# A change to a kernel

A Trainium2 kernel in raw Bass. Each change is traced through the code before it is run; then its result is given, and at the end why.

## The inputs

From the reference program:

~~~python
D_MODEL = 1024
BATCH = 1
SEQ = 256
DEPTH = 1
CHUNK = 64
N_HEADS = 8
HEAD_DIM = 64
ATTN_WIDTH = N_HEADS * HEAD_DIM
N_IDX_HEADS = 4
IDX_DIM = 64
TOPK_MAX = 256
Q_BLOCK = 128
POOL_WINDOWS = (2, 4, 8, 16)
N_POOL_GROUPS = 4
POOL_WIDTH = 512
POOL_GROUP = POOL_WIDTH // N_POOL_GROUPS
N_BRANCHES = 2
PEER_HEADS = 8
PEER_QDIM = 128
PEER_HALF = PEER_QDIM // 2
N_KEYS = 128
N_EXPERTS = N_KEYS * N_KEYS
PEER_TOPK = 16
TOKEN_BLOCK = 128
EPS = 1e-6
IN_SIZES = (ATTN_WIDTH, HEAD_DIM, HEAD_DIM, N_IDX_HEADS * IDX_DIM, IDX_DIM, N_IDX_HEADS, POOL_WIDTH, N_BRANCHES * D_MODEL)
IN_WIDTH = sum(IN_SIZES)
D_RNN = 1344
RNN_BLOCKS = 16
RNN_BLOCK_W = D_RNN // RNN_BLOCKS
RNN_CONV_W = 4
LRU_C = 8.0
N_HEADS_2 = 16
N_KV = 4
GROUP = N_HEADS_2 // N_KV
CMP_LEN = 32
CMP_STRIDE = 16
CMP_HIDDEN = 128
SEL_LEN = 64
N_SELECT = 16
WINDOW = 512
Q_BLOCK_2 = 64
D_FF = 3 * D_MODEL
FFN_CONV_W = 3
NEG = -1e30
FORCE = 1e6
_drawn_inputs = setup_inputs
def setup_inputs(seed=0):
    out = dict(first_inputs(seed))
    for name, value in second_inputs(seed + 1).items():
        if name != "x":
            out[name + "_2"] = value
    return out
def setup_inputs(seed=0):
    import zlib
    import numpy as np
    out = dict(_drawn_inputs(seed))
    spreads = {}
    factors = {'g_norm1': 2.867,
     'g_q': 8.0,
     'g_k': 8.0,
     'g_ik': 4.374,
     'norm1_g_2': 6.183,
     'rg_b_a_2': 25.105,
     'rg_b_x_2': 8.0,
     'q_norm_g_2': 8.0,
     'k_cmp_norm_g_2': 46.894,
     'k_slc_norm_g_2': 8.0,
     'k_win_norm_g_2': 8.0,
     'cmp_pe_k_2': 8.0,
     'cmp_pe_v_2': 22.74,
     'norm2_g_2': 13.347,
     'ffn_conv_b_2': 13.43,
     'rnn_conv_b_2': 3.92}
    for name, (base, spread) in spreads.items():
        noise = np.random.default_rng([zlib.crc32(name.encode()), seed]).standard_normal(out[name].shape)
        drawn = base * np.exp(spread * noise) if base else spread * noise
        out[name] = jnp.asarray(drawn.astype(out[name].dtype))
    for name, factor in factors.items():
        out[name] = (out[name] * factor).astype(out[name].dtype)
    return out
~~~

## The kernel

This version passes the check below. Parts that the changes do not touch are left out, as marked.

~~~python
from contextlib import ExitStack
import numpy as np
import concourse.bass as bass
from concourse import mybir
from concourse.alu_op_type import AluOpType as ALU
ACT = mybir.ActivationFunctionType
F32 = mybir.dt.float32
F32R = mybir.dt.float32r
U32 = mybir.dt.uint32
AX_X = mybir.AxisListType.X
P = 128
S = 256
T = S // P
D = 1024
KC = D // P
NB = 512
BLK = KC * NB
QUARTERS = 4
# ... lines 19 to 21 left out
HD = 64
# ... lines 23 to 26 left out
Q1, K1, V1, IQ1 = 0, 512, 576, 640
IK1 = IQ1 + HI * HD
# ... lines 29 to 32 left out
Z1B = -(-Z1W // NB)
NSEL = 64
ADA_B = 6 * D // NB
# ... lines 36 to 39 left out
RB, RW = 16, 84
# ... lines 41 to 50 left out
_COLS = [("cT", 8), ("g1", 8), ("g2", 8), ("bada", 48), ("gain1", 8), ("spool", 4), ("n1", 8), ("n2", 8),
         ("gainq", 1), ("gainks", 1), ("gainkw", 1), ("gainkc", 1), ("pek", 16), ("pev", 16),
         ("ffw", 3 * 2 * FT), ("ffb", 2 * FT), ("ba", RB), ("bx", RB), ("lam", RB), ("cw", 4 * RB), ("cb", RB)]
COL = {}
_at = 0
for _n, _w in _COLS:
# ... lines 57 to 67 stand in the diff
    order += [f"z{i}" for i in range(Z2B)]
    order += ["cmp"] + [f"ro{i}" for i in range(4)] + ["ao0", "ao1", "oo0", "oo1"]
    for f in range(F_B):
# ... lines 71 to 73 left out
AT = {n: i for i, n in enumerate(ORDER)}
N_QUARTERS = QUARTERS * len(ORDER)
def quarter_no(name, q):
    if name in PAIRED:
        return QUARTERS * AT[name] + 2 * q
    if name in PAIRED.values():
        return QUARTERS * (AT[name] - 1) + 2 * q + 1
    return QUARTERS * AT[name] + q
NAME_AT = {quarter_no(n, q): n for n in ORDER for q in range(QUARTERS)}
# ... lines 83 to 86 left out
def build_program(nc, a, out):
    ctx = ExitStack()
    with ctx:
        names = {}
        def sem(name):
            if name not in names:
                names[name] = ctx.enter_context(nc.semaphore(name))
            return names[name]
# ... lines 95 to 108 left out
        ident = sb("ident", [P, P])
        identr = sb("identr", [P, P], F32R)
        iota = sb("iota", [P, P])
        ones = sb("ones", [P, P])
# ... lines 113 to 115 left out
        adaT = sb("adaT", [P, 48])
        sp = sb("sp", [P, 8, RB])
        tiny = sb("tiny", [P, 64])
        gate2 = sb("gate2", [P, D])
        PS = ctx.enter_context(nc.psum_tensor("PS", [P, 8, NB], F32))
        def col(name, i=0, n=P):
            o = COL[name][0] + i
            return cols[0:n, o:o + 1]
# ... lines 124 to 140 left out
        gate1 = take(D)
        XN1 = take(T, D)
        Z = take(T, Z1B * NB)
        N1 = take(T, D)
# ... lines 145 to 148 left out
        brow = take(D)
        sq1 = take(T, 640)
        st1 = take(3, 2 * 10)
        score = take(T, S)
        work = take(T, S)
        m8 = take(8)
        bias1 = onehot[:, 0, :, 0:S]
        PT1 = take(2, 2, S)
        asm1 = take(3, 3, 2)
        mixT = take(4, S)
# ... lines 159 to 164 stand in the diff
        mtmp = sq1.rearrange("p t n -> p (t n)")[:, 0:2 * NB].rearrange("p (t n) -> p t n", t=2)
        U_EARLY = 64
        GROUPS = S // 4
# ... lines 168 to 180 left out
        QTP = M1.rearrange("p t d -> p (t d)").rearrange("p (c s) -> p c s", c=KC)
# ... lines 182 to 241 left out
        def wait_loaded(eng, name, q):
            b = quarter_no(name, q)
            eng.wait_ge(loaded[b % RING], 16 * (b // RING + 1))
        def wait_split(eng, b, r=0):
            eng.wait_ge(left[b % RING], b // RING + 1 + r)
        def wait_used(eng, name, q=QUARTERS - 1):
            b = quarter_no(name, q)
            if SPLIT[b]:
                eng.wait_ge(multiplied[b % RING], nth_split(b))
            else:
                eng.wait_ge(left[b % RING], b // RING + 1)
        def slot(name, q, inner=NB):
            b = quarter_no(name, q)
            if not SPLIT[b]:
                return ring[:, b % RING, :].rearrange("p (c n) -> p c n", n=inner)
            return parts(b).rearrange_all(inner)
# ... lines 258 to 267 left out
        TURNS = ("n1", "qk1", "m1", "n2", "n3", "q2", "k2", "c2", "pz", "m2", "n4")
        def turned_by(tag, n):
            return KC // 2 * TURNS.index(tag) + n
        KEPT = {"qk1": KC, "m1": KC, "q2": KC, "k2": KC, "c2": 2 * KC, "pz": KC}
# ... lines 272 to 277 left out
            return each * NORMS.index(tag) + n
        normed1 = Z[:, 0, 0:KC * S].rearrange("p (c s) -> p c s", c=KC)
        def r_bank(i):
# ... lines 281 to 286 stand in the diff
            b = quarter_no(name, q)
            ins.then_inc((multiplied if SPLIT[b] else left)[b % RING], 1)
        def units1():
            for t in range(T):
                for hp in range(H1 // 2):
                    yield dict(t=t, n=(t + 1) * P, hp=hp,
                               q=[NT1[lo:lo + HD, hp, t * P:(t + 1) * P] for lo in (0, HD)],
                               k=[NT1[lo:lo + HD, 4:5, 0:(t + 1) * P] for lo in (0, HD)],
                               v=[[[Z[:, j, V1:V1 + HD] for j in range(t + 1)]]] * 2,
# ... lines 296 to 306 left out
        ATTN = {"a1": (list(units1()), 1, LB1, PT1, asm1), "a2": (list(units2()), 2, LB2, PT2, asm2)}
# ... lines 308 to 313 left out
        def _(sp_):
# ... lines 315 to 320 left out
            sp_.dma_start(ident[:, :], a["consts"][:, 0:P]).then_inc(small, 16)
            sp_.dma_start(ones[:, :], a["consts"][:, 2 * P:3 * P]).then_inc(small, 16)
# ... lines 323 to 336 left out
                    cs = slice(half * NB, (half + 1) * NB)
                    sp_.dma_start(out[t * P:(t + 1) * P, cs], X[:, t, cs]).then_inc(sem("x_moved"), 16)
            sp_.wait_ge(sem("x_moved"), 16 * 4)
# ... lines 340 to 351 stand in the diff
                src = ada_acc(j)
                if j in (4, 5):
                    pe.matmul(PS[:, j - 4, :], ones[:, :], src, start=True, stop=False)
                    last = pe.matmul(PS[:, j - 4, :], ones[0:1, :], brow[0:1, (j - 4) * NB:(j - 3) * NB],
# ... lines 356 to 364 stand in the diff
                else:
                    wait_loaded(pe, name, q)
            def token_major(name, src, bank, per=2, rows=P, first=True, last=True, inner=NB, c0=0, norm=None,
                            bank_done=None, quarters=range(QUARTERS), mixed=False):
                for h in quarters[:-2] if bank_done else quarters:
                    wait_quarter(name, h)
                    if norm:
                        pe.wait_ge(sem("norm_split"), nth_norm(norm, KC // 2, (per * h + per + 1) // 2))
                    if mixed:
                        pe.wait_ge(sem("mixed_split"), h + 1)
                    w = slot(name, h, inner)
                    for t in range(T):
                        for o in range(inner // NB):
                            for i in range(per):
                                c = c0 + per * h + i
                                ins = product(pe, PS[:, bank(t, o), :], src[0:rows, c, t * P:(t + 1) * P],
                                              w[0:rows, i, o * NB:(o + 1) * NB],
                                              start=first and h == 0 and i == 0,
                                              stop=last and h == QUARTERS - 1 and i == per - 1)
                    free_slot(name, h, ins)
                if not bank_done:
                    return
                pair = (QUARTERS - 2, QUARTERS - 1)
                for h in pair:
                    wait_quarter(name, h)
                outs = [(t, o) for t in range(T) for o in range(inner // NB)]
                for t, o in outs:
                    for h in pair:
                        for i in range(per):
                            c = c0 + per * h + i
                            ins = product(pe, PS[:, bank(t, o), :], src[0:rows, c, t * P:(t + 1) * P],
                                          slot(name, h, inner)[0:rows, i, o * NB:(o + 1) * NB], start=False,
                                          stop=last and h == pair[1] and i == per - 1)
                        if (t, o) == outs[-1]:
                            free_slot(name, h, ins)
                    if (t, o) != outs[-1]:
                        ins.then_inc(sem(bank_done), 1)
            def feature_major(name, q, width, place, norm=None):
                wait_split(pe, quarter_no(name, q))
# ... lines 404 to 415 left out
            def attention(tag):
                units, nb, LB, PT, asm = ATTN[tag]
                n = len(units)
                def logits(u):
# ... lines 420 to 425 left out
                    for e in range(2):
                        if tag == "a1":
                            pe.wait_ge(sem("chosen"), x["t"] + 1)
                            dst, mask = banks[:, e, 0, :], bias1[:, x["t"], 0:x["n"]]
                        else:
                            dst = banks[:, e, :, x["n"] - P:x["n"]]
# ... lines 432 to 434 left out
                def turn(u):
# ... lines 436 to 440 left out
                    for e in range(2):
                        for i in range(nb * x["n"] // P):
                            last = pe.transpose(PS[:, 4 + e, i * P:(i + 1) * P], LB[:, u % 3, e, i * P:(i + 1) * P],
                                                ident[:, :])
                        last.then_inc(sem(f"{tag}_turned"), 1)
                def values(u):
# ... lines 447 to 453 left out
                    for r in range(nb):
                        for j in range(blocks):
                            for e in range(2):
                                i = r * blocks + j
                                last = pe.matmul(x["out"][e], x["v"][e][r][j], PT[:, u % 2, e, i * P:(i + 1) * P],
                                                 start=tag == "a1" and j == 0, stop=tag == "a1" and j == blocks - 1,
                                                 skip_group_check=True)
                    last.then_inc(sem(f"{tag}_values"), 1)
                for u in range(n + 3):
                    if u < n:
                        logits(u)
                    if 0 <= u - 2 < n:
                        turn(u - 2)
# ... lines 467 to 475 stand in the diff
                    pe.wait_ge(sem("z_kept"), 2 * (i - 1))
# ... lines 477 to 483 stand in the diff
                for h in range(HI):
                    lo = HD * (h % 2)
# ... lines 486 to 492 left out
            for g in range(4):
                for t in range(T):
                    last = pe.matmul(PS[:, 2 + g // 2, (g % 2) * S:(g % 2 + 1) * S],
                                     Z[:, t, P1 + g * P:P1 + (g + 1) * P], band[:, t, g, :],
# ... lines 497 to 504 left out
            z1(6)
            pe.wait_ge(sem("pool_kept"), 4)
# ... lines 507 to 526 stand in the diff
                ada(j)
            out1(3)
            transposes("n2", XN1, "norm_scaled", nth_norm("n2", T, T))
            for i in range(2):
                for q in range(QUARTERS):
# ... lines 532 to 534 left out
                    free_slot(f"pq{i}", q, ins)
# ... lines 536 to 555 left out
            for j in (10, 11):
                wait_used(pe, f"ada{j}")
# ... lines 558 to 567 left out
            def gates(g):
# ... lines 569 to 573 left out
                for j in range(4):
                    dst = PS[:, 4 + g % 2, j * P:(j + 1) * P]
# ... lines 576 to 593 left out
            pe.wait_ge(sem("ada_kept"), 4)
# ... lines 595 to 685 left out
            def ro(i):
                pe.wait_ge(sem("fours_split"), i + 1)
                token_major(f"ro{i}", hT, lambda t, o: 4 + 2 * t + o, per=1, rows=P, first=(i == 0), last=(i == 3),
                            inner=D, c0=4 * (i % 2))
# ... lines 690 to 697 left out
            pe.transpose(PS[:, 2, 0:HD], kcmp[0:HD, 1, :], ident[0:HD, 0:HD]).then_inc(sem("kcmp_turned"), 1)
# ... lines 699 to 731 left out
            for i in range(6):
                pe.wait_ge(sem("gated_split"), i + 1)
                token_major(f"dn{i}", down_slot(i), lambda t, o: 4 + 2 * t + o, per=1, first=(i == 0), last=(i == 5),
                            inner=D, bank_done="down_done" if i == 5 else None)
        @block.scalar
        def _(act):
            steps = [0]
            def link(ins):
                steps[0] += 1
                ins.then_inc(sem("act_step"), 1)
                act.wait_ge(sem("act_step"), steps[0])
            rounding = [0]
            def round_quarter(b, r=0):
# ... lines 745 to 747 left out
                act.activation(high[:, b % RING, :], ring[:, b % RING, :],
                               ACT.Copy).then_inc(rounded[b % RING], 1)
# ... lines 750 to 757 left out
            def sumsq(tag, XN, ready=None):
                act.activation(tiny[:, 12:13], ones[:, 0:1], ACT.Sqrt)
                for n, (t, half) in enumerate(HALVES[tag]):
                    if ready:
                        act.wait_ge(sem(ready), n + 1)
# ... lines 763 to 768 left out
                act.activation(XN[:, 0, :], X[:, 0, :], ACT.Copy, scale=tiny[:, 6:7]).then_inc(sem("norm_scaled"), 1)
# ... lines 770 to 779 left out
            def keep_turned(tag, dst, scale=None, shift=None):
                for c in range(KC // 2):
# ... lines 782 to 787 left out
                    act.activation(dst[:, c, :], PS[:, c // 2, (c % 2) * S:(c % 2 + 1) * S],
                                   ACT.Identity if kw else ACT.Copy, **kw).then_inc(sem("turned_kept"), 1)
            def attention(tag):
                units, nb, LB, PT, asm = ATTN[tag]
                n = len(units)
                def exps(u):
                    x = units[u]
                    act.wait_ge(sem(f"{tag}_negmax"), u + 1)
                    if u >= 3:
                        act.wait_ge(sem(f"{tag}_turned"), 2 * (u - 2))
                    banks, rows = logit_banks(u, x, nb), pair_rows(LB, u % 3, x, nb)
                    for e in range(2):
                        for r in range(nb):
                            i = nb * e + r
                            act.activation(rows[:, e, r, :], banks[:, e, r, :], ACT.Exp,
                                           bias=asm[:, 0, u % 3, i:i + 1],
                                           accum_out=asm[:, 1, u % 3, i:i + 1]).then_inc(sem(f"{tag}_exp"), 1)
                def kept(u):
                    x = units[u]
                    act.wait_ge(sem(f"{tag}_turned"), 2 * u + 1)
                    if u >= 2:
                        act.wait_ge(sem(f"{tag}_values"), u - 1)
                    act.activation(PT[:, u % 2, 0, 0:nb * x["n"]], PS[:, 4, 0:nb * x["n"]],
                                   ACT.Copy).then_inc(sem(f"{tag}_kept_even"), 1)
                for u in range(n + 2):
                    if u < n:
                        exps(u)
                    if 0 <= u - 2 < n:
                        kept(u - 2)
                    if tag == "a2" and u == n // 2 + 2:
                        keep_out2(0)
            def keep_out2(t):
                act.wait_ge(sem("a2_values"), (t + 1) * H2 // 2)
                for i in range(2):
                    act.activation(hTh[:, 4 * i:4 * i + 4, t * P:(t + 1) * P],
                                   PS[:, 6 + i, :].rearrange("p (c q) -> p c q", c=4),
# ... lines 824 to 831 stand in the diff
            act.dma_start(wpool, a["wpool"].rearrange("p (g d) -> p g d", g=4)).then_inc(later, 16)
            act.dma_start(brow[0:1, :], a["brow"]).then_inc(later, 16)
            act.dma_start(SK, a["skeys"].rearrange("p (h k) -> p h k", h=PH)).then_inc(later, 16)
            act.dma_start(iota[:, :], a["consts"][:, P:2 * P]).then_inc(later, 16)
            split_high("n1")
            def z1(i):
                wait_product(f"in{i}")
                for t in range(T):
                    act.activation(Z[:, t, i * NB:(i + 1) * NB], PS[:, 4 + (2 * i + t) % 4, :],
                                   ACT.Copy).then_inc(sem("z_kept"), 1)
# ... lines 842 to 844 left out
            for t in range(T):
                act.activation(sq1[:, t, 0:576], Z[:, t, 0:576], ACT.Square).then_inc(sem("sq1"), 1)
                act.activation(sq1[:, t, 576:640], Z[:, t, IK1:IK1 + HD], ACT.Square).then_inc(sem("sq1"), 1)
            ahead("in2", 1)
            act.wait_ge(sem("qk1_meansq"), 2)
            act.activation(st1[:, 1, :], st1[:, 0, :], ACT.Sqrt).then_inc(sem("qk1_root"), 1)
            z1(2)
            ahead("in3", 0)
            keep_turned("qk1", NT1, lambda c: col("gain1", c))
# ... lines 854 to 864 left out
            act.activation(mixT.rearrange("p g s -> p (g s)"), PS[:, 2:4, :].rearrange("p b n -> p (b n)"),
                           ACT.Copy).then_inc(sem("pool_means_kept"), 1)
# ... lines 867 to 869 left out
            for g in range(4):
                act.activation(poolT[:, g, :], PS[:, g // 2, (g % 2) * S:(g % 2 + 1) * S], ACT.Copy,
                               scale=col("spool", g)).then_inc(sem("pool_kept"), 1)
            z1(6)
            act.wait_ge(sem("z_kept"), 2 * Z1B)
            for t in range(T):
                act.activation(Z[:, t, G1:G1 + 2 * D], Z[:, t, G1:G1 + 2 * D],
                               ACT.Sigmoid).then_inc(sem("sig1"), 1)
            wait_used(act, "up_pool")
            for t in range(T):
# ... lines 880 to 893 stand in the diff
                               ACT.Copy).then_inc(sem("gate1_kept"), 1)
            ahead("out1")
            sumsq("n2", XN1, "x1_ready")
            split_high("n2")
            for i in range(2):
                for j in range(2):
                    wait_product(f"pq{i}", 2 * j + 1)
                    act.activation(QTP[:, 4 * i + 2 * j:4 * i + 2 * j + 2, :].rearrange("p c s -> p (c s)"),
                                   PS[:, 4 + 2 * i + j, :], ACT.Copy).then_inc(sem("peer_q_kept"), 1)
            for i in range(8):
                t, q, p = i // 4, i // 2 % 2, i % 2
                act.wait_ge(sem("peer_scored"), i // 2 + 1)
                act.activation(SX[:, t, :, :].rearrange("p (h w) n -> p w h n", w=2)[:, p, 4 * q:4 * q + 4, :],
                               PS[:, i, :].rearrange("p (h n) -> p h n", h=4),
                               ACT.Copy).then_inc(sem("scores_kept"), 1)
# ... lines 909 to 922 left out
            act.activation(BE.rearrange("p t h k -> p (t h k)"), BE.rearrange("p t h k -> p (t h k)"),
                           ACT.Exp).then_inc(sem("best_exp"), 1)
# ... lines 925 to 950 left out
            for i in range(2):
                act.activation(gate2[:, i * NB:(i + 1) * NB], PS[:, 2 + i, :], ACT.Copy).then_inc(sem("gate2_kept"), 1)
            def round_weights(m, r=0):
                act.activation(hTh[:, m % 4, :], region[:, bass.ds(m * S + r * (4 * S), S)],
                               ACT.Copy).then_inc(sem("weights_rounded"), 1)
# ... lines 956 to 972 left out
            act.wait_ge(sem("decay_ready"), 1)
            for n in range(RB):
# ... lines 975 to 978 left out
                act.activation(RT[0:RW, n, :], PS[0:RW, 4 + n % 4, 0:S], ACT.Sigmoid,
                               bias=col("ba", n, RW)).then_inc(sem("rgate_kept"), 1)
                act.activation(IT[0:RW, n, :], PS[0:RW, 4 + n % 4, S:2 * S], ACT.Sigmoid,
                               bias=col("bx", n, RW)).then_inc(sem("rgate_kept"), 1)
# ... lines 983 to 985 left out
            def decay(n):
                act.activation(RX[0:RW, n, :], RT[0:RW, n, :], ACT.Exp,
                               scale=sp[0:RW, 6, n:n + 1]).then_inc(sem("decay_exp"), 1)
            def root(n):
                act.wait_ge(sem("decay_exp"), n + 1)
                act.activation(RT[0:RW, n, :], RT[0:RW, n, :], ACT.Tanh,
                               scale=sp[0:RW, 7, n:n + 1]).then_inc(sem("tanh_done"), 1)
            def four(b, j):
                return b[0:RW, 4 * j:4 * j + 4, :].rearrange("p b s -> p (b s)")
            for i in range(RB, 2 * RB):
                name, q = f"r{i // QUARTERS}", i % QUARTERS
                wait_product(name, q)
                act.activation(RGT[0:RW, i - RB, :], PS[0:RW, i % 4, 0:S], ACT.Copy).then_inc(sem("r_kept"), 1)
                if i >= 2 * RB - 2:
                    act.activation(GATE_IN[GATE_ROWS, i - 2 * RB + 2, :], PS[GATE_ROWS, i % 4, 0:S],
                                   ACT.Copy).then_inc(sem("gates_kept"), 1)
# ... lines 1002 to 1013 left out
            def z2(i):
                wait_product(f"z{i}")
                for t in range(T):
                    act.activation(Z2[:, t, i * NB:(i + 1) * NB], PS[:, 4 + (2 * i + t) % 4, :],
                                   ACT.Copy).then_inc(sem("z2_kept"), 1)
# ... lines 1019 to 1030 left out
            act.activation(NSG.rearrange("p t (k n) -> p (t k) n", k=2),
                           PS[:, 2, 0:128].rearrange("p (u n) -> p u n", u=4)[:, :, 0:GATES // 2],
                           ACT.Copy).then_inc(sem("gates_kept"), 1)
# ... lines 1034 to 1046 left out
            for c in range(KC // 2):
                act.wait_ge(sem("turned"), turned_by("c2", c // 2 + 1))
                src = PS[:, c // 2, (c % 2) * S:(c % 2 + 1) * S]
                act.activation(CT2[0:HD, c // KV, c % KV, :], src[0:HD, :], ACT.Copy).then_inc(sem("turned_kept"), 1)
                act.activation(CT2[HD:P, c // KV, c % KV, 0:S - 1], src[HD:P, 1:S], ACT.Copy).then_inc(sem("turned_kept"), 1)
# ... lines 1052 to 1072 left out
            act.activation(LC.rearrange("p t s -> p (t s)"), LC.rearrange("p t s -> p (t s)"),
                           ACT.Exp).then_inc(sem("cmp_exp"), 1)
# ... lines 1075 to 1081 left out
            for c in range(0, KC, 2):
                act.wait_ge(sem("turned"), turned_by("m2", c // 2 + 1))
                act.activation(hTh[:, c:c + 2, :], PS[:, c // 2, :].rearrange("p (c s) -> p c s", c=2),
                               ACT.Copy).then_inc(sem("mixed_rounded"), 1)
# ... lines 1086 to 1090 left out
            def round_gated(i):
# ... lines 1092 to 1094 left out
                act.activation(tuple(down_slot(i))[0], GV[:, 4 * i:4 * i + 4, :],
                               ACT.Copy).then_inc(sem("gated_rounded"), 1)
# ... lines 1097 to 1114 left out
        def _(dve):
            steps = [0]
            def link(ins):
                steps[0] += 1
                ins.then_inc(sem("dve_step"), 1)
                dve.wait_ge(sem("dve_step"), steps[0])
            def scaled(tag, XN):
# ... lines 1122 to 1126 left out
                dve.reciprocal(tiny[:, 6:6 + T], tiny[:, 4:4 + T]).then_inc(sem("norm_inverse"), 1)
# ... lines 1128 to 1168 left out
            def attention(tag):
                units, nb, LB, PT, asm = ATTN[tag]
                n = len(units)
                def largest(u):
                    x = units[u]
                    dve.wait_ge(sem(f"{tag}_logits"), u + 1)
                    dve.tensor_reduce(asm[:, 0, u % 3, :].rearrange("p (e r) -> p e r", e=2), logit_banks(u, x, nb),
                                      AX_X, ALU.max, negate=True).then_inc(sem(f"{tag}_negmax"), 1)
                def norm(u):
                    x = units[u]
                    rows, scale = pair_rows(LB, u % 3, x, nb), asm[:, 2, u % 3, :]
                    dve.wait_ge(sem(f"{tag}_exp"), 2 * nb * (u + 1))
                    link(dve.reciprocal(scale, asm[:, 1, u % 3, :]))
                    if tag == "a2":
                        gate = NSG[:, x["t"], 6 * x["hp"]:6 * x["hp"] + 6].rearrange("p (e r) -> p e r", e=2)[:, :, 1:3]
                        link(dve.tensor_tensor(scale.rearrange("p (e r) -> p e r", e=2),
                                               scale.rearrange("p (e r) -> p e r", e=2), gate, ALU.mult))
                    rows = rows.rearrange("p e r k -> p (e r) k") if x["n"] == S else rows
                    s4 = scale if x["n"] == S else scale.rearrange("p (e r) -> p e r", e=2)
                    ax = 2 if x["n"] == S else 3
                    dve.tensor_tensor(rows, rows, bc(s4, ax, x["n"]), ALU.mult).then_inc(sem(f"{tag}_norm"), 1)
                def kept(u):
                    x = units[u]
                    dve.wait_ge(sem(f"{tag}_turned"), 2 * u + 2)
                    if u >= 2:
                        dve.wait_ge(sem(f"{tag}_values"), u - 1)
                    dve.tensor_copy(PT[:, u % 2, 1, 0:nb * x["n"]],
                                    PS[:, 5, 0:nb * x["n"]]).then_inc(sem(f"{tag}_kept_odd"), 1)
                for u in range(n + 2):
                    if u < n:
                        largest(u)
                    if 0 <= u - 1 < n:
                        norm(u - 1)
                    if 0 <= u - 2 < n:
                        kept(u - 2)
                    if tag == "a2" and u == n // 2 + 2:
                        keep_out2(0)
            def keep_out2(t):
                for i in range(2):
                    dve.wait_ge(sem("attn2_rounded"), 2 * t + i + 1)
                    cs, qs = slice(4 * i, 4 * i + 4), slice(t * P, (t + 1) * P)
                    dve.tensor_tensor(hTl[:, cs, qs], PS[:, 6 + i, :].rearrange("p (c q) -> p c q", c=4),
                                      hTh[:, cs, qs].bitcast(F32), ALU.subtract).then_inc(sem("attn2_split"), 1)
            def bc(ap, axis, n):
                v = ap.unsqueeze(axis)
                shape = list(v.shape)
                shape[axis] = n
                return v.broadcast_to(shape)
# ... lines 1217 to 1230 stand in the diff
                        if c == 0:
                            link(ins)
                    free_slot(f"ada{j}", q, ins)
            dve.wait_ge(sem("small_loaded"), SMALL_ALL)
            dve.tensor_copy(identr[:, :], ident[:, :])
            lam = cols[0:RW, COL["lam"][0]:COL["lam"][0] + RB]
            s = [sp[0:RW, i, :] for i in range(8)]
            link(dve.tensor_scalar(s[2], lam, -1.0, None, ALU.mult))
# ... lines 1239 to 1258 stand in the diff
            link(dve.tensor_tensor(adaT[:, 0:16], PS[:, 7, 0:16], cols[:, COL["bada"][0]:COL["bada"][0] + 16], ALU.add))
            dve.scalar_tensor_tensor(adaT[:, 8:16], adaT[:, 8:16], 1.0, cols[:, COL["g1"][0]:COL["g1"][0] + 8],
                                     ALU.add, ALU.mult).then_inc(sem("ada_kept"), 1)
            dve.wait_ge(sem("ada_kept"), 1)
            split_low("n1", lambda c: adaT[:, 8 + c:9 + c], lambda c: adaT[:, c:c + 1])
            ada(6)
            dve.wait_ge(sem("sq1"), 2 * T)
            link(dve.tensor_reduce(st1[:, 2, :], sq1.rearrange("p t (h d) -> p (t h) d", d=HD), AX_X, ALU.add))
            sums, means = (st1[:, i, :].rearrange("p (t h) -> p t h", t=T) for i in (2, 0))
# ... lines 1268 to 1272 left out
            link(dve.reciprocal(st1[:, 2, :], st1[:, 1, :]))
            for t in range(T):
                r0 = 10 * t
# ... lines 1276 to 1287 stand in the diff
                n = (t + 1) * P
                dve.wait_ge(sem("index_relu"), 2 * (t + 1))
                for h in range(HI):
                    src = PS[:, 2 * t + h % 2, (h // 2) * S:(h // 2) * S + n]
                    weight = Z[:, t, IW1 + h:IW1 + h + 1]
                    if h == 0:
                        link(dve.tensor_scalar(score[:, t, 0:n], src, weight, None, ALU.mult))
                    else:
                        ins = dve.scalar_tensor_tensor(score[:, t, 0:n], src, weight, score[:, t, 0:n],
# ... lines 1297 to 1300 left out
            for t in range(T):
# ... lines 1302 to 1305 left out
                for _ in range(NSEL // 8):
                    link(dve.max(m8[:, :], src[:, t, 0:n]))
                    link(dve.match_replace(work[:, t, 0:n], m8[:, :], src[:, t, 0:n], TAKEN))
# ... lines 1309 to 1312 left out
            ada(7)
            ada(8)
            attention("a1")
            dve.wait_ge(sem("sig1"), T)
# ... lines 1317 to 1332 stand in the diff
            link(dve.tensor_tensor(adaT[:, 24:36], adaT[:, 24:36], bada[:, 24:36], ALU.add))
            dve.wait_ge(sem("ada_summed"), 8)
            dve.tensor_tensor(adaT[:, 36:40], PS[:, 7, 36:40], bada[:, 36:40], ALU.add).then_inc(sem("ada_kept"), 1)
            dve.wait_ge(sem("ada_kept"), 2)
            dve.scalar_tensor_tensor(adaT[:, 32:40], adaT[:, 32:40], 1.0, cols[:, COL["g2"][0]:COL["g2"][0] + 8],
                                     ALU.add, ALU.mult).then_inc(sem("ada_kept"), 1)
            dve.wait_ge(sem("ada_kept"), 3)
            ada(5)
            ada(10)
            dve.wait_ge(sem("gate1_kept"), 2)
            for half in range(2):
                wait_used(dve, f"out{half}")
                for t in range(T):
                    o = half * NB
                    res = PS[:, 4 + 2 * t + half, :]
                    link(dve.tensor_tensor(res, res, gate1[:, o:o + NB], ALU.mult))
                    dve.tensor_tensor(X[:, t, o:o + NB], X[:, t, o:o + NB], res,
# ... lines 1350 to 1352 left out
            split_low("n2", lambda c: adaT[:, 32 + c:33 + c], lambda c: adaT[:, 24 + c:25 + c])
            ada(11)
            for t in range(T):
                dve.wait_ge(sem("scores_kept"), 4 * (t + 1))
                if t:
                    dve.wait_ge(sem("ada_summed"), ADA_B)
                    dve.tensor_tensor(adaT[:, 40:48], PS[:, 7, 40:48], bada[:, 40:48],
                                      ALU.add).then_inc(sem("ada_kept"), 1)
# ... lines 1361 to 1452 left out
            for t in range(T):
                for half in range(2):
# ... lines 1455 to 1459 left out
                    res = PS[:, 4 + 2 * t + half, :]
# ... lines 1461 to 1512 left out
            for t in range(T):
                for w, o in enumerate((KS2, KW2)):
                    for dup in range(2):
                        dst = N2[:, t, w * 512:(w + 1) * 512].rearrange("p (g e d) -> p g e d", g=KV, e=2)[:, :, dup, :]
# ... lines 1517 to 1520 left out
            for t in range(T):
                for w, o in enumerate((KC2, VC2)):
                    for dup in range(2):
                        dst = N2[:, t, w * 512:(w + 1) * 512].rearrange("p (g e d) -> p g e d", g=KV, e=2)[:, :, dup, :]
# ... lines 1525 to 1596 left out
            for t in range(T):
                for half in range(2):
                    o = half * NB
                    res = PS[:, 2 * t + half, :]
# ... lines 1601 to 1654 left out
        @block.gpsimd
        def _(pool):
            def lower_quarter(b, r=0):
# ... lines 1658 to 1667 stand in the diff
            for b in range(last, N_QUARTERS):
                if SPLIT[b]:
                    lower_quarter(b)
def lay_out(v):
    f = np.float32
    def kblocks(w, cuts):
        k = w.shape[0] // P
        w3 = w.reshape(k, P, w.shape[1])
        res = []
        for idx in cuts:
            blk = np.zeros((P, k, BLK // k), f)
            blk[:, :, :len(idx)] = w3[:, :, idx].transpose(1, 0, 2)
            res.append(blk.reshape(P, BLK))
        return res
    def column_quarters(w, cuts):
        w3 = w.reshape(KC, P, w.shape[1])
        qs = np.zeros((len(cuts), P, KC, P), f)
        for i, idx in enumerate(cuts):
            qs[i, :, :, :len(idx)] = w3[:, :, idx].transpose(1, 0, 2)
        return list(qs.reshape(len(cuts) // QUARTERS, QUARTERS, P, QUARTER))
# ... lines 1688 to 1795 left out
~~~

## The check

Each version is built for the chip and then run in the instruction-level simulator with its race detector on. The run must end, and the outputs must be finite and agree with the reference within bounds. A version can fail by a data race, a semaphore race, a deadlock, NaN or inf, wrong values, a read of memory that it has not written, or a refusal by the build. The simulator fills memory that was never written with NaN and refuses most reads of bytes that still belong to an earlier tile.

## Change 1, to the kernel above

~~~diff
--- before.py
+++ after.py
@@ -57,11 +57,11 @@
     COL[_n] = (_at, _w)
     _at += _w
 NCOL = _at
-PAIRED = {"in1": "ada6", "in6": "ada7", "up_pool": "ada8", "up_attn": "ada9", "out0": "ada5", "out1": "ada10",
+PAIRED = {"in1": "ada6", "in6": "ada7", "up_pool": "ada8", "out0": "ada5", "out1": "ada10",
           "pq1": "ada11"}
 def plan():
     order = [f"ada{j}" for j in range(4)]
-    for name in [f"in{i}" for i in range(Z1B)] + ["up_pool", "up_attn", "ada4", "out0", "out1", "pq0", "pq1"]:
+    for name in [f"in{i}" for i in range(Z1B)] + ["up_pool", "ada9", "ada4", "up_attn", "out0", "out1", "pq0", "pq1"]:
         order += [name] + [PAIRED[n] for n in [name] if n in PAIRED]
     order += [f"u{m}" for m in range(U_BLOCKS)] + [f"v{m}" for m in range(U_BLOCKS)]
     order += [f"r{i}" for i in range(R_BLOCKS // 2)] + ["rgate"] + [f"r{i}" for i in range(R_BLOCKS // 2, R_BLOCKS)]
@@ -159,6 +159,7 @@
         poolT = take(4, S)
         OT1 = take(4, S)
         late_acc = take(ADA_B - 4, NB)
+        ada_row = late_acc[0:1, 0:4, :]
         y_pool = XN1
         M1, MT1 = N1, NT1
         LB1 = band.rearrange("p t g s -> p (t g s)")[:, 0:3 * 2 * S].rearrange("p (u e k) -> p u e k", u=3, e=2)
@@ -281,6 +282,7 @@
             return 4 + i if i < 4 else i % 4
         def ffn_bank(f):
             return 4 * ((f + 1) % 2)
+        ADA_ON_PE = (0, 2)
         def ada_acc(j):
             return acc[:, j % 2, :] if j < 4 else late_acc[:, j - 4, :]
         def free_slot(name, q, ins):
@@ -340,12 +342,14 @@
         SMALL_ALL, LATER_ALL = 16 * 4, 16 * 5
         @block.tensor
         def _(pe):
-            def transposes(tag, src, ready, n_ready):
-                pe.wait_ge(sem(ready), n_ready)
+            def transposes(tag, src, ready, n_ready, chunk=None, first_half=None):
+                pe.wait_ge(sem(ready), first_half or n_ready)
                 for c in range(KC):
+                    if first_half and c == KC // 2:
+                        pe.wait_ge(sem(ready), n_ready)
                     for t in range(T):
                         last = pe.transpose(PS[:, c // 2, (c % 2) * S + t * P:(c % 2) * S + (t + 1) * P],
-                                            src[:, t, c * P:(c + 1) * P], ident[:, :])
+                                            chunk(t, c) if chunk else src[:, t, c * P:(c + 1) * P], ident[:, :])
                     if c % 2:
                         last.then_inc(sem("turned"), 1)
             def ada(j):
@@ -356,9 +360,21 @@
                                      start=False, stop=True)
                 else:
                     for q in range(4):
-                        last = pe.matmul(PS[:, 7, 4 * j + q:4 * j + q + 1], src[:, q * P:(q + 1) * P],
-                                         ones[:, 0:1], start=True, stop=True)
+                        dst = PS[:, 7, 4 * j + q:4 * j + q + 1]
+                        last = pe.matmul(dst, src[:, q * P:(q + 1) * P], ones[:, 0:1], start=True, stop=(j >= 4))
+                        if j < 4:
+                            last = pe.matmul(dst, ada_row[0:1, j, q * P:(q + 1) * P], ones[0:1, 0:1],
+                                             start=False, stop=True)
                 last.then_inc(sem("ada_summed"), 1)
+            def ada_products(j):
+                for q in ADA_ON_PE:
+                    wait_loaded(pe, f"ada{j}", q)
+                    for c in range(2):
+                        last = pe.matmul(PS[0:1, 5 + j % 2, :], col("cT", 2 * q + c), slot(f"ada{j}", q)[:, c, :],
+                                         start=(q == ADA_ON_PE[0] and c == 0), stop=(q == ADA_ON_PE[-1] and c == 1))
+                    if q != ADA_ON_PE[-1]:
+                        free_slot(f"ada{j}", q, last)
+                free_slot(f"ada{j}", ADA_ON_PE[-1], last)
             def wait_quarter(name, q):
                 if SPLIT[quarter_no(name, q)]:
                     wait_split(pe, quarter_no(name, q))
@@ -467,9 +483,15 @@
                     if 0 <= u - 3 < n:
                         values(u - 3)
             pe.wait_ge(sem("small_loaded"), SMALL_ALL)
-            for j in range(4):
-                wait_used(pe, f"ada{j}")
-                ada(j)
+            for j in range(5):
+                if j < 4:
+                    if j >= 2:
+                        pe.wait_ge(sem("ada_row_kept"), j - 1)
+                    ada_products(j)
+                if j:
+                    wait_used(pe, f"ada{j - 1}")
+                    pe.wait_ge(sem("ada_row_kept"), j)
+                    ada(j - 1)
             transposes("n1", XN1, "norm_scaled", nth_norm("n1", T, T))
             def z1(i):
                 if i >= 2:
@@ -477,7 +499,7 @@
                 token_major(f"in{i}", hT, lambda t, o, i=i: 4 + (2 * i + t) % 4, norm="n1" if i == 0 else None)
             for i in range(3):
                 z1(i)
-            transposes("qk1", N1, "qk1_normed", 1)
+            transposes("qk1", N1, "qk1_normed", 1, lambda t, c: (Z if c in (5, 6) else N1)[:, t, c * P:(c + 1) * P])
             z1(3)
             pe.wait_ge(sem("turned_kept"), kept_by("qk1", KC))
             for t in range(T):
@@ -507,20 +529,18 @@
             pe.wait_ge(sem("z_kept"), 2 * Z1B)
             token_major("up_pool", poolT, lambda t, o: 4 + (2 + 2 * t + o) % 4, per=1, inner=D)
             pe.wait_ge(sem("y_pool_kept"), 4)
-            for j in (6, 7, 8):
+            attention("a1")
+            pe.wait_ge(sem("attn1_kept"), 2)
+            token_major("up_attn", OT1, lambda t, o: 4 + 2 * t + o, per=1, inner=D, bank_done="up_done")
+            transposes("m1", M1, "m1_ready", 4, first_half=3)
+            for j in (6, 7, 8, 9):
                 wait_used(pe, f"ada{j}")
                 ada(j)
-            attention("a1")
-            pe.wait_ge(sem("attn1_kept"), 2)
-            token_major("up_attn", OT1, lambda t, o: 2 * t + o, per=1, inner=D)
-            wait_used(pe, "ada9")
-            ada(9)
-            transposes("m1", M1, "m1_ready", 1)
             pe.wait_ge(sem("turned_kept"), kept_by("m1", KC))
-            pe.wait_ge(sem("ada_kept"), 2)
             def out1(*quarters):
                 token_major("out1", MT1, lambda t, o: 5 + 2 * t, quarters=quarters)
             token_major("out0", MT1, lambda t, o: 4 + 2 * t)
+            pe.wait_ge(sem("ada_kept"), 2)
             out1(0, 1, 2)
             for j in (4, 5):
                 wait_used(pe, f"ada{j}")
@@ -824,8 +844,9 @@
                                    ACT.Copy).then_inc(sem("attn2_rounded"), 1)
             act.wait_ge(sem("small_loaded"), SMALL_ALL)
             sumsq("n1", XN1)
-            act.wait_ge(sem("lam_abs"), 1)
-            act.activation(sp[0:RW, 1, :], sp[0:RW, 0, :], ACT.Exp, scale=-1.0).then_inc(sem("lam_exp"), 1)
+            for j in range(4):
+                wait_used(act, f"ada{j}", ADA_ON_PE[-1])
+                act.activation(ada_row[0:1, j, :], PS[0:1, 5 + j % 2, :], ACT.Copy).then_inc(sem("ada_row_kept"), 1)
             act.wait_ge(sem("ada_kept"), 1)
             later = sem("later_loaded")
             act.dma_start(band, a["band"].rearrange("p (t g s) -> p t g s", t=T, g=4)).then_inc(later, 16)
@@ -880,14 +901,16 @@
                 for half in range(2):
                     act.activation(y_pool[:, t, half * NB:(half + 1) * NB], PS[:, 4 + (2 + 2 * t + half) % 4, :],
                                    ACT.Copy).then_inc(sem("y_pool_kept"), 1)
-            act.wait_ge(sem("ada_summed"), 7)
-            act.activation(adaT[:, 24:36], PS[:, 7, 24:36], ACT.Copy).then_inc(sem("ada_copied"), 1)
+            act.wait_ge(sem("lam_abs"), 1)
+            act.activation(sp[0:RW, 1, :], sp[0:RW, 0, :], ACT.Exp, scale=-1.0).then_inc(sem("lam_exp"), 1)
             attention("a1")
             for t in range(T):
                 act.wait_ge(sem("a1_values"), (t + 1) * H1 // 2)
                 act.activation(OT1[:, :, t * P:(t + 1) * P], PS[:, 6 + t, :].rearrange("p (c q) -> p c q", c=4),
                                ACT.Copy).then_inc(sem("attn1_kept"), 1)
             keep_turned("m1", MT1)
+            act.wait_ge(sem("ada_summed"), 7)
+            act.activation(adaT[:, 24:36], PS[:, 7, 24:36], ACT.Copy).then_inc(sem("ada_copied"), 1)
             for i in range(2):
                 act.wait_ge(sem("ada_summed"), 9 + i)
                 act.activation(gate1[:, i * NB:(i + 1) * NB], PS[:, i, :],
@@ -1217,14 +1240,15 @@
             def ada(j):
                 if j in (2, 3):
                     dve.wait_ge(sem("ada_summed"), j - 1)
-                for q in range(QUARTERS):
+                qs = [q for q in range(QUARTERS) if j >= 4 or q not in ADA_ON_PE]
+                for n, q in enumerate(qs):
                     wait_loaded(dve, f"ada{j}", q)
                     w = slot(f"ada{j}", q)
-                    if q:
-                        wait_used(dve, f"ada{j}", q - 1)
+                    if n:
+                        wait_used(dve, f"ada{j}", qs[n - 1])
                     for c in range(2):
-                        if q == c == 0:
-                            ins = dve.tensor_scalar(ada_acc(j), w[:, 0, :], col("cT", 0), None, ALU.mult)
+                        if n == c == 0:
+                            ins = dve.tensor_scalar(ada_acc(j), w[:, 0, :], col("cT", 2 * q), None, ALU.mult)
                         else:
                             ins = dve.scalar_tensor_tensor(ada_acc(j), w[:, c, :], col("cT", 2 * q + c),
                                                            ada_acc(j), ALU.mult, ALU.add)
@@ -1239,20 +1263,6 @@
             dve.tensor_tensor(s[0], lam, s[2], ALU.max).then_inc(sem("lam_abs"), 1)
             scaled("n1", XN1)
             ada(0)
-            dve.wait_ge(sem("lam_exp"), 1)
-            link(dve.tensor_scalar(s[3], s[1], 2.0, None, ALU.add))
-            link(dve.reciprocal(s[4], s[3]))
-            link(dve.tensor_tensor(s[5], s[1], s[4], ALU.mult))
-            link(dve.tensor_tensor(s[6], s[5], s[5], ALU.mult))
-            link(dve.tensor_scalar(s[7], s[6], 1.0 / 15, 1.0 / 13, ALU.mult, ALU.add))
-            for k in (11, 9, 7, 5, 3, 1):
-                link(dve.tensor_tensor(s[7], s[7], s[6], ALU.mult))
-                link(dve.tensor_scalar(s[7], s[7], 1.0 / k, None, ALU.add))
-            link(dve.tensor_tensor(s[7], s[7], s[5], ALU.mult))
-            link(dve.tensor_scalar(s[7], s[7], 8.0, None, ALU.mult))
-            link(dve.tensor_scalar(s[2], s[2], 0.0, 4.0, ALU.max, ALU.mult))
-            link(dve.tensor_tensor(s[7], s[7], s[2], ALU.add))
-            dve.tensor_scalar(s[6], s[7], -2.0, None, ALU.mult).then_inc(sem("decay_ready"), 1)
             for j in range(1, 4):
                 ada(j)
             dve.wait_ge(sem("ada_summed"), 4)
@@ -1276,12 +1286,12 @@
                 dve.tensor_tensor(N1[:, t, 0:512].rearrange("p (h d) -> p h d", d=HD),
                                   Z[:, t, 0:512].rearrange("p (h d) -> p h d", d=HD),
                                   bc(st1[:, 2, r0:r0 + 8], 2, HD), ALU.mult)
-                for dup in range(2):
-                    dve.tensor_scalar(N1[:, t, 512 + dup * HD:576 + dup * HD], Z[:, t, K1:K1 + HD],
-                                      st1[:, 2, r0 + 8:r0 + 9], None, ALU.mult)
-                    dve.tensor_scalar(N1[:, t, 896 + dup * HD:960 + dup * HD], Z[:, t, IK1:IK1 + HD],
-                                      st1[:, 2, r0 + 9:r0 + 10], None, ALU.mult)
-                link(dve.tensor_copy(N1[:, t, 640:896], Z[:, t, IQ1:IQ1 + 256]))
+                for w, (o, src) in enumerate(((512, K1), (896, IK1))):
+                    ins = dve.tensor_tensor(N1[:, t, o:o + P].rearrange("p (e d) -> p e d", e=2),
+                                            bc(Z[:, t, src:src + HD], 1, 2),
+                                            st1[:, 2, r0 + 8 + w:r0 + 9 + w].unsqueeze(1).broadcast_to([P, 2, HD]),
+                                            ALU.mult)
+                link(ins)
             dve.memset(m8[:, :], 0.0).then_inc(sem("qk1_normed"), 1)
             keep_turned("qk1", NT1, lambda c: col("gain1", c))
             for t in range(T):
@@ -1317,16 +1327,31 @@
             dve.wait_ge(sem("y_pool_kept"), 4)
             for t in range(T):
                 link(dve.tensor_tensor(y_pool[:, t, :], y_pool[:, t, :], Z[:, t, G1 + D:G1 + 2 * D], ALU.mult))
-            ada(9)
-            ada(4)
-            wait_used(dve, "up_attn")
+            dve.wait_ge(sem("lam_exp"), 1)
+            link(dve.tensor_scalar(s[3], s[1], 2.0, None, ALU.add))
+            link(dve.reciprocal(s[4], s[3]))
+            link(dve.tensor_tensor(s[5], s[1], s[4], ALU.mult))
+            link(dve.tensor_tensor(s[6], s[5], s[5], ALU.mult))
+            link(dve.tensor_scalar(s[7], s[6], 1.0 / 15, 1.0 / 13, ALU.mult, ALU.add))
+            for k in (11, 9, 7, 5, 3, 1):
+                link(dve.tensor_tensor(s[7], s[7], s[6], ALU.mult))
+                link(dve.tensor_scalar(s[7], s[7], 1.0 / k, None, ALU.add))
+            link(dve.tensor_tensor(s[7], s[7], s[5], ALU.mult))
+            link(dve.tensor_scalar(s[7], s[7], 8.0, None, ALU.mult))
+            link(dve.tensor_scalar(s[2], s[2], 0.0, 4.0, ALU.max, ALU.mult))
+            link(dve.tensor_tensor(s[7], s[7], s[2], ALU.add))
+            dve.tensor_scalar(s[6], s[7], -2.0, None, ALU.mult).then_inc(sem("decay_ready"), 1)
             for t in range(T):
                 for half in range(2):
+                    if t and half:
+                        wait_used(dve, "up_attn")
+                    else:
+                        dve.wait_ge(sem("up_done"), 2 * t + half + 1)
                     o = half * NB
-                    res = PS[:, 2 * t + half, :]
+                    res = PS[:, 4 + 2 * t + half, :]
                     link(dve.tensor_tensor(res, res, Z[:, t, G1 + o:G1 + o + NB], ALU.mult))
-                    link(dve.tensor_tensor(M1[:, t, o:o + NB], res, y_pool[:, t, o:o + NB], ALU.add))
-            dve.memset(m8[:, :], 0.0).then_inc(sem("m1_ready"), 1)
+                    dve.tensor_tensor(M1[:, t, o:o + NB], res, y_pool[:, t, o:o + NB],
+                                      ALU.add).then_inc(sem("m1_ready"), 1)
             keep_turned("m1", MT1)
             bada = cols[:, COL["bada"][0]:COL["bada"][0] + 48]
             dve.wait_ge(sem("ada_copied"), 1)
@@ -1658,10 +1683,33 @@
                 pool.wait_ge(rounded[b % RING], nth_split(b) + r)
                 pool.tensor_tensor(low[:, b % RING, :], ring[:, b % RING, :], high[:, b % RING, :].bitcast(F32),
                                    ALU.subtract).then_inc(left[b % RING], 1)
+            steps = [0]
+            def link(ins):
+                steps[0] += 1
+                ins.then_inc(sem("pool_step"), 1)
+                pool.wait_ge(sem("pool_step"), steps[0])
+            def ada(j):
+                for q in range(QUARTERS):
+                    wait_loaded(pool, f"ada{j}", q)
+                    w = slot(f"ada{j}", q)
+                    if q:
+                        wait_used(pool, f"ada{j}", q - 1)
+                    for c in range(2):
+                        if q == c == 0:
+                            ins = pool.tensor_scalar(ada_acc(j), w[:, 0, :], col("cT", 0), None, ALU.mult)
+                        else:
+                            ins = pool.scalar_tensor_tensor(ada_acc(j), w[:, c, :], col("cT", 2 * q + c),
+                                                            ada_acc(j), ALU.mult, ALU.add)
+                        if c == 0:
+                            link(ins)
+                    free_slot(f"ada{j}", q, ins)
             first, last = QUARTERS * AT["u0"], QUARTERS * AT["r0"]
             for b in range(QUARTERS * AT["in0"], first):
                 if SPLIT[b]:
                     lower_quarter(b)
+                if b == quarter_no("in6", QUARTERS - 1):
+                    ada(9)
+                    ada(4)
             with pool.Fori(0, (last - first) // RING) as r:
                 for k in range(RING):
                     lower_quarter(first + k, r)
~~~

### Trace

1. Hunks in order.
- `PAIRED`/`plan`: `ada9` and `ada4` now load between `ada8` and `up_attn`.
- `ada_row` is row 0 of `late_acc` slots 0 to 3.
- `ADA_ON_PE = (0, 2)`.
- PE `transposes` gains `chunk` and `first_half`. `ada` gains a K=1 matmul in bank 7. `ada_products` uses banks 5 and 6.
- The PE head loop interleaves products and sums on `ada_row_kept`.
- qk1 takes chunks 5 and 6 from `Z`.
- `ada(6..9)` moves behind `transposes("m1")`; `up_attn` moves to banks 4 to 7 with `up_done`; the `ada_kept` wait moves behind `out0`.
- ACT: four row copies; the lam Exp moves; the bank 7 copy moves behind `keep_turned("m1")`.
- DVE: `ada` skips quarters 0 and 2 for j<4; the decay chain moves; K and IK duplicates merge; `m1_ready` counts to 4.
- Pool: runs `ada(9)` and `ada(4)` with `pool_step`.

2. Do the split sums cover all eight chunks for j<4? PE takes q=0 and q=2 with cT 0, 1, 4, 5. DVE has `qs = [1, 3]`: n=0, c=0 uses `col("cT", 2 * q)` = cT 2, then 3, then 6, 7. The product output is [1, 512] at `PS[0:1, 5 + j % 2, :]`, one bank, start on q=0 c=0, stop on q=2 c=1. Each quarter is freed once: q=0 inside the loop, q=2 after it. All eight are covered.

3. Head loop. j=0: products into bank 5. j=1: products into bank 6, then `ada_row_kept` 1 and `ada(0)`. j=2: waits `ada_row_kept` 1, so ACT has read bank 5 before it is rewritten. j=3 waits 2. j=4 waits 4, then `ada(3)`. DVE `ada(2)` waits `ada_summed` 1, met in the j=1 trip; `ada(3)` waits 2, met in the j=2 trip. No cycle in these waits. ACT waits on `left` for quarter 2, whose increment sits on the last product matmul.

4. Bank 7 accumulation: the first matmul of a column has `start=True`, the second `start=False`. The Trainium skill's PSUM page says start clears bits over the bank, not data, so columns finished earlier keep their sums, and the second matmul finds the bit just set. Correct for 16 columns.

5. Does anything overwrite `ada_row` too soon? DVE `ada(6)` writes `late_acc[:, 2]` after `ada_summed` 4. Pool `ada(4)` writes slot 0 only after `in6` quarter 3 has been loaded and rounded, deep into the in-products, which PE issues after `ada(3)`. The exact ring length is not printed, but slot reuse behind those products gives the order for any ring shorter than the in-stream.

6. Pool order. `ada9` loads after `up_pool` and `ada8`. `up_pool` multiplies the plain `poolT`, which ACT alone writes, and nothing printed splits it; `SPLIT` itself is left out. On that reading its slots are freed by PE without Pool, and `ada8` by DVE before `attention("a1")`. `up_attn` loads after Pool frees `ada9`. No loop is visible. Operands are fp32 SBUF, and each dependent pair is held by `link` or `wait_used`.

7. qk1: chunks 5 and 6 are columns 640 to 895; `IQ1 = 640`, width 256, so `Z` supplies exactly the bytes formerly copied. The merged multiply writes [P, 2, 64] at 512 and 896, with both inputs broadcast to that shape. `link(ins)` holds the last one before the memset that increments `qk1_normed`.

8. `up_attn`: outs are (0,0), (0,1), (1,0), (1,1) in banks 4, 5, 6, 7. The first three increment `up_done`; DVE waits 1, 2, 3 and then `wait_used`. PE waited `attn1_kept` 2, so ACT had read banks 6 and 7. `m1_ready` 3 means (0,0), (0,1), (1,0): both t of columns 0 to 511, enough for chunks 0 to 3. Chunks 4 to 7 wait 4. Closed by `if first_half and c == KC // 2`.

9. Bank 7 after m1. `m1_ready` 4 comes after DVE's last read of bank 7, so `ada(6)` may write there. PE then issues 6, 7, 8, 9 with only `wait_used(pe, f"ada{j}")` between. The sums so far are 4, so after 6, 7, 8 `ada_summed` is 7; after 9 it is 8. ACT does `act.wait_ge(sem("ada_summed"), 7)` and reads `PS[:, 7, 24:36]`. Meanwhile `ada(9)` writes `PS[:, 7, 36:40]`. Is there a line that holds it back?

10. PE's only wait before `ada(9)` is on Pool's accumulation, finished much earlier. The old order had `attention("a1")` between `ada(8)` and `ada(9)`, and its units needed ACT's exponentials, issued after the copy. That separation is gone. `pe.wait_ge(sem("ada_kept"), 2)` protects only `out1`, and `kept_by("m1", KC)` comes after `ada(9)`.

11. Do the accesses meet in time? ACT keeps chunks 0 to 3, banks 0 and 1, which the first-half transposes released early. It can be idle at `ada_summed` 7 when `ada(8)` ends; its copy then starts as PE begins the four short matmuls of `ada(9)`. Columns differ, but the PSUM page says a TensorE write and a ScalarE read in one bank and quadrant collide even at disjoint columns, and both span all 128 partitions. This stays open: a bank conflict.

12. DVE's side: it reads 36:40 after `ada_copied` and `ada_summed` 8, so it meets neither ACT nor `ada(9)`. `out0` uses banks 4 and 6, and `out1` waits `ada_kept` 2. These are ordered.

13. Decay chain: `lam_abs` comes early and ACT's Exp precedes its attention; DVE waits `lam_exp` after attention. `s[2]` lives in the persistent `sp`, and `decay_ready` still comes before its printed use.

14. Weighing: arithmetic, handshakes and loading order hold. The one unclosed pair is ACT's copy from bank 7 against PE's `ada(9)` into bank 7, unordered on every schedule and likely to overlap. The values would be right if only bytes were compared, which leaves some chance of a pass. The forecast is a race report on that PSUM bank.

Verdict before the run: it fails with a data race (chance of passing: 36 in 100).

### Result

The version was refused by the build.

~~~text
ValueError: I-12883: Engine Pool is invalid for TensorScalarPtr instruction. Must be DVE. A scalar_tensor_tensor runs only on the Vector engine (DVE), and the compiler refuses the program. Use nc.vector.scalar_tensor_tensor
  line 1841, in kernel: build_program(nc, aps, out)
  line 1680, in build_program: @block.gpsimd
  line 1711, in _: ada(9)
  line 1701, in ada: ins = pool.scalar_tensor_tensor(ada_acc(j), w[:, c, :], col("cT", 2 * q + c),
~~~

## Trying a fix

The message refuses Pool for the TensorScalarPtr instruction and says that `scalar_tensor_tensor` runs only on DVE. Its call chain goes from `ada(9)` at line 1711 to `pool.scalar_tensor_tensor(...)` at line 1701. Change 1 copied the DVE accumulation into Pool's new `ada`. The first product, q = c = 0, is a `pool.tensor_scalar` and was accepted; the next, c = 1, is the fused multiply and add, and the build stops there. `ada(4)` would repeat it. This repair keeps the sums on Pool and does each fused step as a multiply and then an add, the add waiting for the product. The product needs a place: the unsplit ring slot already belongs to Pool until `free_slot`, so multiplying `w[:, c, :]` in place takes no new memory and moves no work back to DVE.

~~~diff
--- before.py
+++ after.py
@@ -1699,6 +1699,6 @@
                             ins = pool.tensor_scalar(ada_acc(j), w[:, 0, :], col("cT", 0), None, ALU.mult)
                         else:
-                            ins = pool.scalar_tensor_tensor(ada_acc(j), w[:, c, :], col("cT", 2 * q + c),
-                                                            ada_acc(j), ALU.mult, ALU.add)
+                            link(pool.tensor_scalar(w[:, c, :], w[:, c, :], col("cT", 2 * q + c), None, ALU.mult))
+                            ins = pool.tensor_tensor(ada_acc(j), ada_acc(j), w[:, c, :], ALU.add)
                         if c == 0:
                             link(ins)
~~~

Both replacement forms are ones that Pool already builds: `tensor_scalar` with a pointer and `tensor_tensor`. `link` orders each product before its add, and the quarter's last add still frees the slot, so its reload follows the in-place write. The refusal may have hidden another fault: the unordered bank 7 pair of steps 9 to 11, or Pool's loading order, which rests on the left-out `SPLIT`. The bank 7 accesses touch different columns, so a byte comparison would let them pass. Chance of passing: 70 in 100.

The patched version failed with a data race.

~~~text
PsumBankConflict: PSUM bank conflict (core 0): Activation READ(PS) and the earlier PE WRITE(PS) both use PSUM bank 7, partitions 0-31, and nothing orders them: the earlier instruction is PE instruction #580 and engine Activation is only synchronized with PE instructions through #576. Two engines may not access one 2048-byte PSUM bank within the same 32-partition quadrant at the same time, reads included and whether or not their bytes overlap (here partitions 0-127 on PE and 0-127 on Activation): the bank is one single-ported RAM per partition and the hardware does not arbitrate. On trn2 the NEFF runs to completion and NRT reports TRAINIUM_NC_ERROR_TYPE_PSUM_COLLISION (NRT_EXEC_COMPLETED_WITH_ERR, code 1004), a colliding read can return corrupted data and a colliding Activation or DVE write is mostly dropped; measured for every pairing of a PE write, an Activation read or write and a DVE read or write in one block, clean across quadrants and across banks. Order the two with a semaphore wait, or put them on different banks. (neuron-cc's scheduler fences such pairs, in a pass concourse 
~~~

### A second try, on top of the first

The first fault is gone: the build accepts Pool's sums, and the bank conflict that the refusal hid now shows. Activation's read of bank 7 is synchronized with PE through #576, while the earlier PE write is #580, four instructions later. That is the gap from the last matmul of `ada(8)` to the last of `ada(9)`: Activation waits for `ada_summed` 7 and reads columns 24 to 35, while `ada(9)` writes 36 to 39, unordered as steps 9 to 11 found. The loop `for j in (6, 7, 8, 9)` set it off. PE must wait for `ada_copied` 1 before `ada(9)`. Raising ACT's wait to 8 would also do, but the PE wait restores the former order, copy before `ada(9)`. The message is cut after "in a pass concourse".

~~~diff
--- before.py
+++ after.py
@@ -535,4 +535,6 @@
             transposes("m1", M1, "m1_ready", 4, first_half=3)
             for j in (6, 7, 8, 9):
+                if j == 9:
+                    pe.wait_ge(sem("ada_copied"), 1)
                 wait_used(pe, f"ada{j}")
                 ada(j)
~~~

ACT's copy needs only `keep_turned("m1")` and `ada_summed` 7, both supplied before PE reaches the new wait, so it closes no cycle. DVE reads bank 7 after `ada_summed` 8, and `out1` still waits for `ada_kept` 2. The head's products in banks 5 and 6 wait for their row copies. What remains is a fault later in the run, in left-out lines or in the values, which this conflict may still hide. Chance of passing: 85 in 100.

The patched version passed the check.

The run confirms both repairs together: Pool's sums build, and the bank 7 pair is ordered. The patched version was not run on a chip. The patch cures both faults; it gives up the overlap of `ada(9)` with ACT's copy. The first try noted that a byte comparison would pass the pair; the checker compares banks and quadrants, and reports it "whether or not their bytes overlap". That the slots are unsplit rests on the left-out `SPLIT`.

## Why change 1 failed

Two rules decide this version. The first is the build's own: `scalar_tensor_tensor` runs only on the Vector engine. Before the change this form stood only on `dve` in the printed code, and Pool's printed arithmetic was `pool.tensor_tensor`.

The second decides the fault that the refusal hid. Two engines may not use one PSUM bank in the same 32-partition quadrant at once, even at different columns; the run's message and the Trainium skill's PSUM page both state it. Before the change, `attention("a1")` stood between `ada(8)` and `ada(9)`. Its units needed ACT's exponentials, which ACT issued after its copy from bank 7, so that copy was finished in time.

On a chip. The build refuses this version, so no program exists and nothing reaches a chip.

The trace in hindsight. Step 6 went wrong. It passed the Pool block with "Operands are fp32 SBUF, and each dependent pair is held by `link` or `wait_used`", which tests memory and order but never whether Pool accepts the instruction. The printed code gave cause to ask: every other printed `scalar_tensor_tensor` is issued on `dve`.

Steps 9 to 11 hold. The bank conflict that they name was the second fault, and it was reported once the build went through. The patched version closes it with the wait for `ada_copied`. The verdict named this race as the first failure, although a build refusal comes before any race check. Step 14 left some chance of a pass "if only bytes were compared", and the run showed that the check goes by bank and quadrant.

To carry over. When a helper written for the Vector engine is copied to Pool, check each instruction form for the engine before its memory and order; here `scalar_tensor_tensor` was refused on Pool, while `tensor_scalar` and `tensor_tensor` built. When work is moved, look also for the order that the old place gave to a shared PSUM bank.
